# Transformer block with adaptive norm, gated convolution, differential attention and merge

A Trainium2 kernel in Tile, and a series of changes to it. Each change is traced through the code, then its result is given.

The kernel builds a list of steps with `do` and `use`, and `run_plan` walks it, issuing weight loads and splitting each weight piece into a `hi` and a `lo` part a few items ahead. Tokens are transposed on the tensor engine, and `spread_rows` multiplies `ones` by a `diag` tile to spread the row norms. `ada_items` computes the scale and shift vectors `scT` and `shT`, and `modulate` applies them to fill `H` and the context tiles. Keys, values, queries, convolution, attention, merge and output projection follow, with their matmuls going into eight PSUM banks of tag `bank`, evacuated by the scalar and vector engines. Order comes from tracked tile dependences and from the slots of each tag, which are handed out at first write in code order.

## The inputs

The reference program's inputs, by name, type and shape:

~~~text
x: float32 [1, 256, 2048]
c: float32 [1, 2048]
ctx: float32 [1, 256, 2048]
c_ctx: float32 [2048]
w_ada: float32 [1, 2048, 6144]
b_ada: float32 [1, 6144]
w_in: float32 [1, 2048, 12288]
conv_w: float32 [1, 3, 1024]
diff_lambda: float32 [1, 4, 64]
subln_w: float32 [1, 128]
w_out_a: float32 [1, 1024, 2048]
w_out_b: float32 [1, 1024, 2048]
w_o: float32 [1, 2048, 2048]
final_norm_w: float32 [2048]
~~~

## The kernel

This version passes the check below.

~~~python
import math
from contextlib import ExitStack
import numpy as np
import concourse.bass as bass
import concourse.tile as tile
from concourse import mybir
from concourse._compat import with_exitstack
F32 = mybir.dt.float32
F32R = mybir.dt.float32r
BF16 = mybir.dt.bfloat16
AF = mybir.ActivationFunctionType
ALU = mybir.AluOpType
AX = mybir.AxisListType
P = 128
D = 2048
T = 256
KT = D // P
GROUPS = [(0, 1), (1, 1), (2, 2), (4, 3), (7, 3), (10, 3), (13, 3)]
CONVW = 1024
NH = 8
HD = 64
A_XA, A_GB, A_GC, A_ZA = 0, 1024, 2048, 3072
Q_OFF, K_OFF, V_OFF, ZB_OFF, G_OFF = 4096, 5120, 6144, 7168, 8192
EPS = 1e-6
QK_SCALE = HD ** -0.5
LAM_INIT = 0.8 - 0.6 * math.exp(0.0)
C_ID, C_ONE, C_COS, C_SIN = 0, 128, 256, 512
C_ALL = 768
RAWB, ADAB, T1B = 6, 5, 5
AHEAD = 4
ATT0, ATTS = 1, 3
KEEP, LAG = 8, 2
WARM = 16
def shape_constants():
    f = np.float32
    rows = T // 64
    row = np.repeat(np.arange(rows, dtype=f), 64)
    col = np.tile(np.arange(64, dtype=f), rows)
    inv = np.power(f(10000.0), -np.arange(0, 32, 2, dtype=f) / f(32)).astype(f)
    ar, ac = row[:, None] * inv, col[:, None] * inv
    ang = np.concatenate([ar, ar, ac, ac], axis=-1).astype(f)
    cos, sin = np.cos(ang).astype(f), np.sin(ang).astype(f)
    sign = np.where((np.arange(64) % 32) < 16, f(-1), f(1))
    k = np.zeros((P, C_ALL), f)
    k[:, C_COS:C_COS + T] = np.concatenate([cos.T, cos.T], 0)
    k[:, C_SIN:C_SIN + T] = np.concatenate([(sin * sign).T, (sin * sign).T], 0)
    k[:, C_ONE:C_ONE + P] = 1.0
    k[:, C_ID:C_ID + P] = np.eye(P, dtype=f)
    return k
@with_exitstack
def block_kernel(ctx: ExitStack, tc: tile.TileContext, x, c, cx, c_ctx, w_ada, b_ada, w_in, conv_w,
                 diff_lambda, subln_w, w_out_a, w_out_b, w_o, final_w, consts, out):
    nc = tc.nc
    V, A, G, E = nc.vector, nc.scalar, nc.gpsimd, nc.tensor
    one = ctx.enter_context(tc.tile_pool(name="one", bufs=1))
    wp = ctx.enter_context(tc.tile_pool(name="wp", bufs=4))
    sm = ctx.enter_context(tc.tile_pool(name="sm", bufs=2))
    early = ExitStack()
    p1 = early.enter_context(tc.tile_pool(name="p1", bufs=2))
    ps = ctx.enter_context(tc.tile_pool(name="ps", bufs=8, space=bass.MemoryType.PSUM))
    def bank(name):
        return ps.tile([P, 512], F32, tag="bank", name=name)
    specs, made = {}, {}
    def later(name, shape, tag, dtype=F32):
        specs[name] = (shape, dtype, tag)
        def get():
            if name not in made:
                made[name] = one.tile(shape, dtype, tag=tag, name=name)
            return made[name]
        return get
    plan = []
    def do(fn, *args):
        plan.append((None, lambda _, fn=fn, args=args: fn(*args)))
    def use(spec, fn):
        plan.append((spec, fn))
    def split(raw, hi, lo):
        A.copy(hi, raw)
        V.tensor_tensor(lo, raw, hi.bitcast(F32), op=ALU.subtract)
    def piece(w, k0, nk, c0, name, dst=None):
        return (w, k0, nk, c0, 512, name, True, dst)
    def rawpiece(w, k0, nk, c0, width, name):
        return (w, k0, nk, c0, width, name, False, None)
    room = {True: RAWB, False: ADAB}
    def run_plan():
        loads = [s for s, _ in plan if s is not None]
        kind = [s[6] or s[3] >= 2 * D for s in loads]
        queue = {t: [n for n in range(len(loads)) if kind[n] == t] for t in (True, False)}
        open_, raws, parts = {True: 0, False: 0}, {}, {}
        state = {"split": 0}
        def advance(done):
            while True:
                n = state["split"]
                if n in raws and n < done + AHEAD:
                    name, two, dst = loads[n][5:]
                    if two:
                        nk = loads[n][2]
                        hi, lo = dst() if dst else (wp.tile([P, nk, 512], F32R, tag="hi", name=f"hi_{name}"),
                                                    wp.tile([P, nk, 512], F32R, tag="lo", name=f"lo_{name}"))
                        split(raws.pop(n), hi, lo)
                        parts[n] = (hi, lo)
                        open_[True] -= 1
                    else:
                        parts[n] = raws.pop(n)
                    state["split"] += 1
                    continue
                ready = [q[0] for t, q in queue.items() if q and open_[t] < room[t]]
                if not ready:
                    return
                n = min(ready)
                w, k0, nk, c0, width, name = loads[n][:6]
                pool, tag = (wp, "raw") if kind[n] else (p1, "ada")
                raw = pool.tile([P, nk, width], F32, tag=tag, name=f"raw_{name}", bufs=RAWB if pool is wp else ADAB)
                nc.sync.dma_start(raw, w[k0 * P:(k0 + nk) * P, c0:c0 + width].rearrange("(k p) n -> p k n", p=P))
                raws[n] = raw
                queue[kind[n]].pop(0)
                open_[kind[n]] += 1
        n = 0
        for spec, fn in plan:
            if spec is None:
                fn(None)
            else:
                advance(n)
                fn(parts.pop(n))
                if not spec[6]:
                    open_[kind[n]] -= 1
                n += 1
    cst = one.tile([P, C_ALL], F32, name="cst")
    nc.sync.dma_start(cst[:, 0:C_COS], consts[:, 0:C_COS])
    cosT, sinT = cst[:, C_COS:C_COS + T], cst[:, C_SIN:C_SIN + T]
    ones, ident = cst[:, C_ONE:C_ONE + P], cst[:, C_ID:C_ID + P]
    H = one.tile([P, KT, 2, T], F32R, name="H")
    hc = {}
    NV = 105
    vec = one.tile([P, P], F32, tag="kT0", name="vec")
    nc.sync.dma_start(vec[0:16, :], c.rearrange("b (k p) -> (b k) p", p=P))
    nc.sync.dma_start(vec[16:32, :], c_ctx.rearrange("(k p) -> k p", p=P))
    nc.sync.dma_start(vec[32:80, :], b_ada.rearrange("b (k p) -> (b k) p", p=P))
    nc.sync.dma_start(vec[80:104, :], conv_w.rearrange("b t (k p) -> (b t k) p", p=P))
    nc.sync.dma_start(vec[104:105, :], subln_w)
    csg = one.tile([P, 32], F32, name="csg")
    nlam = one.tile([P, 1], F32, name="nlam")
    G.memset(nlam, 1.0)
    A.activation(csg[:, 0:1], nlam, AF.Sigmoid)
    warm = bank("warm")
    for n in range(WARM):
        E.transpose(warm[:, 0:P], ident, ident)
    vt_ps = bank("vt_ps")
    E.transpose(vt_ps[:, :NV], vec[0:NV, :], ident[0:NV, 0:NV])
    vt = one.tile([P, NV], F32, name="vt")
    V.tensor_copy(vt, vt_ps[:, :NV])
    bT, convT = vt[:, 32:80], vt[:, 80:104]
    subT = one.tile([P, 1], F32, name="subT")
    V.tensor_scalar(subT, vt[:, 104:105], 1.0 - LAM_INIT, None, op0=ALU.mult)
    cT = one.tile([P, KT, 32], F32, name="cT")
    G.memset(cT, 0.0)
    A.activation(csg, vt[:, 0:32], AF.Sigmoid)
    A.activation(nlam, csg[:, 0:1], AF.Sqrt)
    V.tensor_tensor(cT[:, :, 0:2].rearrange("p k s -> p s k"), vt[:, 0:32].rearrange("p (s k) -> p s k", s=2),
                    csg.rearrange("p (s k) -> p s k", s=2), op=ALU.mult)
    def load_late():
        nc.sync.dma_start(cst[:, C_COS:C_ALL], consts[:, C_COS:C_ALL])
        dl = sm.tile([P, 4, HD], F32, tag="b2", name="dl")
        nc.sync.dma_start(dl, diff_lambda.rearrange("b f d -> b (f d)").broadcast_to([P, 4 * HD])
                          .rearrange("p (f d) -> p f d", d=HD))
        dl2 = dl.rearrange("p (a b) d -> p a b d", b=2)
        lam2 = sm.tile([P, 2], F32, tag="lam", name="lam2")
        V.tensor_tensor(dl2[:, :, 0, :], dl2[:, :, 0, :], dl2[:, :, 1, :], op=ALU.mult)
        V.tensor_reduce(lam2, dl2[:, :, 0, :], AX.X, ALU.add)
        A.activation(lam2, lam2, AF.Exp)
        V.tensor_tensor(nlam, lam2[:, 1:2], lam2[:, 0:1], op=ALU.subtract)
        V.tensor_scalar(nlam, nlam, -LAM_INIT, None, op0=ALU.add)
    def rstd_of(ssq, n, width, name):
        w = sm.tile([P, 4, width], F32, tag="rs", name=f"{name}_w")
        v, s, r, t = (w[:, i, :] for i in range(4))
        V.tensor_scalar(v, ssq, 1.0 / n, EPS, op0=ALU.mult, op1=ALU.add)
        A.activation(s, v, AF.Sqrt)
        V.reciprocal(r, s)
        V.tensor_tensor(t, r, r, op=ALU.mult)
        V.tensor_tensor(t, t, v, op=ALU.mult)
        V.tensor_scalar(t, t, -0.5, 1.5, op0=ALU.mult, op1=ALU.add)
        V.tensor_tensor(r, r, t, op=ALU.mult)
        return r
    XT = [one.tile([P, KT // 2, T], F32, tag=f"xt{n}", name=f"XT{n}") for n in range(4)]
    def xt(s, k, n):
        return XT[2 * s + k // 8][:, k % 8:k % 8 + n, :]
    half = D // 2
    xins = {}
    def load_tokens(s, t):
        for n in range(2):
            if s == 0:
                if n == 0:
                    whole = one.tile([P, 2, half], F32, tag=f"vv{t}", name=f"xin{s}{t}")
                xin = whole[:, n]
            else:
                pool, tag, bufs = ((wp, "raw", RAWB), (wp, "raw", RAWB), (p1, "ada", ADAB), (p1, "hctx", 2))[t * 2 + n]
                xin = pool.tile([P, half], F32, tag=tag, name=f"xin{s}{t}{n}", bufs=bufs)
            nc.sync.dma_start(xin, (x, cx)[s][0, t * P:(t + 1) * P, n * half:(n + 1) * half])
            xins[s, t, n] = xin
    rows = [sm.tile([P, T], F32, tag="t1", bufs=T1B, name=f"rstd{s}") for s in range(2)]
    stats = {}
    def transpose_tokens(s):
        ssq = sm.tile([P, 2, 2], F32, tag="ssq", name=f"ssq{s}")
        tot = sm.tile([P, 2], F32, tag="tot", name=f"tot{s}")
        for t in range(2):
            xin = [xins.pop((s, t, n)) for n in range(2)]
            junk = sm.tile([P, 2, half], BF16, tag="b4", name=f"junk{s}{t}")
            for g in range(KT // 4):
                pt = bank(f"xt_{s}{t}{g}")
                for i in range(4):
                    E.transpose(pt[:, i * P:(i + 1) * P], xin[g // 2][:, (g % 2 * 4 + i) * P:(g % 2 * 4 + i + 1) * P],
                                ident)
                A.copy(xt(s, g * 4, 4)[:, :, t * P:(t + 1) * P], pt.rearrange("p (k q) -> p k q", q=P))
            for n in range(2):
                V.scalar_tensor_tensor(junk[:, n], xin[n], 1.0, xin[n], op0=ALU.mult, op1=ALU.mult,
                                       accum_out=ssq[:, t, n:n + 1])
        V.tensor_tensor(tot, ssq[:, :, 0], ssq[:, :, 1], op=ALU.add)
        r = rstd_of(tot, D, 2, f"r{s}")
        diag = [sm.tile([P, P], F32, tag="b2", name=f"diag{s}{t}") for t in range(2)]
        for t in range(2):
            V.tensor_scalar(diag[t], ident, r[:, t:t + 1], None, op0=ALU.mult)
        stats[s] = diag
        if s:
            room.update({True: RAWB, False: ADAB})
    def spread_rows(s):
        pr = bank(f"rows{s}")
        for t in range(2):
            E.matmul(pr[:, t * P:(t + 1) * P], ones, stats[s][t], start=True, stop=True)
        A.copy(rows[s], pr[:, 0:T])
    def load_context():
        load_tokens(1, 0)
        load_tokens(1, 1)
    scT = one.tile([P, KT, 2], F32, name="scT")
    shT = one.tile([P, KT, 2], F32, name="shT")
    def ada_items(k0, nk, part):
        width = nk * P
        per = {1: 8, 2: 4, 3: 2, 4: 2}[nk]
        box = {}
        items = []
        def fn(kk):
            def f(raw):
                if kk == 0:
                    box["pa"] = bank(f"ada_{part}_{k0}")
                pa = box["pa"]
                for i in range(per):
                    k = kk + i
                    q = 32 * (k % 4)
                    E.matmul(pa[q:q + 32, 0:width], cT[:, k, :], raw[:, i, :], start=k < 4, stop=k >= KT - 4)
                if kk + per == KT:
                    box["row"] = sm.tile([P, width], F32, tag="b2", name=f"arow_{part}_{k0}")
                    A.copy(box["row"], pa[:, 0:width])
            return f
        def finish():
            row = box["row"]
            pt = bank(f"adat_{part}_{k0}")
            for i in range(nk):
                E.transpose(pt[:, i * P:(i + 1) * P], row[:, i * P:(i + 1) * P], ident)
            sums = sm.tile([P, nk, 2], F32, tag="adas", name=f"adas_{part}_{k0}")
            V.tensor_reduce(sums, pt[:, 0:width].rearrange("p (k j a) -> p k a j", j=4, a=32)[:, :, 0:2, :], AX.X, ALU.add)
            dst = (shT, scT)[part][:, k0:k0 + nk, :]
            b = bT[:, part * KT + k0:part * KT + k0 + nk].unsqueeze(2).broadcast_to([P, nk, 2])
            V.scalar_tensor_tensor(dst, sums, float(part), b, op0=ALU.add, op1=ALU.add)
        for kk in range(0, KT, per):
            items.append((rawpiece(w_ada[0], kk, per, part * D + k0 * P, width, f"ada{part}_{k0}_{kk}"), fn(kk)))
        return items, finish
    def modulate(k0, nk, streams=(0, 1)):
        for s in streams:
            hf = sm.tile([P, nk, T], F32, tag="b4", name=f"hf{k0}{s}")
            dst = H[:, k0:k0 + nk]
            if s:
                dst = p1.tile([P, nk, 2, T], F32R, tag="hctx", name=f"hctx{k0}")
                hc.update({k0 + i: dst[:, i] for i in range(nk)})
            for i in range(nk):
                sc, sh = scT[:, k0 + i, s:s + 1], shT[:, k0 + i, s:s + 1]
                hi, lo = dst[:, i, 0, :], dst[:, i, 1, :]
                V.scalar_tensor_tensor(hf[:, i, :], xt(s, k0 + i, 1)[:, 0, :], sc, rows[s], op0=ALU.mult, op1=ALU.mult)
                A.activation(hi, hf[:, i, :], AF.Identity, bias=sh)
                V.scalar_tensor_tensor(lo, hf[:, i, :], sh, hi.bitcast(F32), op0=ALU.add, op1=ALU.subtract)
    def cols_by_tokens(pb, parts, i, ct, m, first, last):
        hi, lo = parts
        cs = slice(ct * P, (ct + 1) * P)
        full = m.rearrange("p a t -> p (a t)")
        if first:
            E.matmul(pb, hi[:, i, cs], full, start=True, stop=False)
        E.matmul(pb[:, T:2 * T], lo[:, i, cs], m[:, 0, :], start=False, stop=first and last)
        if not first:
            E.matmul(pb, hi[:, i, cs], full, start=False, stop=last)
    kT = [later(f"kT{j}", [P, 4, 2, T], f"kT{j}") for j in range(2)]
    vv = [later(f"vv{j}", [P, 4, 512], f"vv{j}") for j in range(2)]
    def stream(s, k):
        return hc[k] if s else H[:, k]
    def cuts(k0, nk):
        return [(k, min(2, k0 + nk - k)) for k in range(k0, k0 + nk, 2)]
    def value_mms(pb, parts, i, b, k, first, last):
        hi, lo = parts
        ts = slice((b % 2) * P, (b % 2) * P + P)
        h = stream(b // 2, k)
        hh, hl = h[:, 0, ts], h[:, 1, ts]
        for n, (l, r) in enumerate(((hh, hi[:, i, :]), (hh, lo[:, i, :]), (hl, hi[:, i, :]))):
            E.matmul(pb, l, r, start=first and n == 0, stop=last and n == 2)
    def key_mms(pb, parts, i, ct, s, k, first, last):
        hi, lo = parts
        cs = slice(ct * P, (ct + 1) * P)
        h = stream(s, k)
        for n, (l, r) in enumerate(((hi, h[:, 0, :]), (hi, h[:, 1, :]), (lo, h[:, 0, :]))):
            E.matmul(pb[:, s * T:(s + 1) * T], l[:, i, cs], r, start=first and n == 0, stop=last and n == 2)
    def first_keys(parts, j, s):
        for ct in range(4):
            pb = bank(f"k_{j}{ct}{s}")
            key_mms(pb, parts, 0, ct, s, 0, True, True)
            A.copy(kT[j]()[:, ct, s, :], pb[:, s * T:(s + 1) * T])
    def first_values(parts, j, s):
        for b in (2 * s, 2 * s + 1):
            pb = bank(f"v_{j}{b}")
            value_mms(pb, parts, 0, b, 0, True, True)
            A.copy(vv[j]()[:, b, :], pb)
    def key_steps(k0, nk, j):
        box, held, last = {}, [], k0 + nk
        def step(kk, per, s, ct):
            parts = held[(kk - k0) // 2]
            if (s, kk) == (0, k0):
                box[ct] = bank(f"k{k0}_{j}{ct}")
            for i in range(per):
                key_mms(box[ct], parts, i, ct, s, kk + i, kk + i == k0, kk + i == last - 1)
            if s and kk + per == last:
                dst = kT[j]()[:, ct].rearrange("p s t -> p (s t)")
                V.tensor_tensor(dst, box[ct], dst, op=ALU.add)
        out = []
        for kk, per in cuts(k0, nk):
            out.append((piece(w_in[0], kk, per, K_OFF + j * 512, f"k{j}_{kk}"), held.append))
            out += [(None, lambda _, a=(kk, per, 0, ct): step(*a)) for ct in range(4)]
        for ct in range(4):
            out += [(None, lambda _, a=(kk, per, 1, ct): step(*a)) for kk, per in cuts(k0, nk)]
        return out
    def value_steps(k0, nk, j):
        box, held = {}, []
        def step(kk, per, b):
            if kk == k0:
                box[b] = bank(f"v{k0}_{j}{b}")
            for i in range(per):
                value_mms(box[b], held[-1], i, b, kk + i, kk + i == k0, kk + i == k0 + nk - 1)
            if kk + per == k0 + nk:
                dst = vv[j]()[:, b, :]
                V.tensor_tensor(dst, box[b], dst, op=ALU.add)
        out = []
        for kk, per in cuts(k0, nk):
            out.append((piece(w_in[0], kk, per, V_OFF + j * 512, f"v{j}_{kk}"), held.append))
            out += [(None, lambda _, a=(kk, per, b): step(*a)) for b in range(4)]
        return out
    def joined(pb, name, dst=None):
        half = sm.tile([P, T], F32, tag="t1", bufs=T1B, name=f"half_{name}")
        A.copy(half, pb[:, T:2 * T])
        full = sm.tile([P, T], F32, tag="t1", bufs=T1B, name=f"full_{name}") if dst is None else dst
        V.tensor_tensor(full, pb[:, 0:T], half, op=ALU.add)
        return full
    def project_items(w, c0, nk, mov, evac, name):
        box = {}
        def fn(kk):
            def f(parts):
                for ct in range(4):
                    if kk == 0:
                        box[ct] = bank(f"{name}_{ct}")
                    for i in range(2):
                        cols_by_tokens(box[ct], parts, i, ct, mov(kk + i), kk + i == 0, kk + i == nk - 1)
                    if kk + 2 == nk:
                        evac(ct, box[ct])
            return f
        return [(piece(w, kk, 2, c0, f"{name}_{kk}"), fn(kk)) for kk in range(0, nk, 2)]
    def h_lat(k):
        return H[:, k]
    def rope(dst, t, name):
        sh = sm.tile([P, T], F32, tag="t1", bufs=T1B, name=f"rope_{name}")
        V.stream_shuffle(sh, t, [i ^ 16 for i in range(32)])
        V.tensor_tensor(sh, sh, sinT, op=ALU.mult)
        V.tensor_tensor(dst, t, cosT, op=ALU.mult)
        V.tensor_tensor(dst, dst, sh, op=ALU.add)
    late = {}
    def open_late():
        late["M"] = ctx.enter_context(tc.tile_pool(name="p2", bufs=1)).tile([P, KT, 2, T], F32R, name="M")
    for t in range(2):
        load_tokens(0, t)
    room.update({True: RAWB - 2, False: ADAB - 1})
    do(transpose_tokens, 0)
    (scale, scale_end), (shift, shift_end) = ada_items(*GROUPS[0], 1), ada_items(*GROUPS[0], 0)
    for n, it in enumerate(scale + shift):
        use(*it)
        if n == 0:
            do(load_context)
            do(spread_rows, 0)
        if n == len(scale):
            do(scale_end)
    do(shift_end)
    do(modulate, 0, 1, (0,))
    held = []
    for n, (off, j) in enumerate(((K_OFF, 0), (K_OFF, 1), (V_OFF, 0), (V_OFF, 1))):
        def first(parts, f=(first_keys, first_values)[n // 2], j=j):
            f(parts, j, 0)
            held.append((f, parts, j))
        use(piece(w_in[0], 0, 1, off + j * 512, f"first{n}"), first)
    do(transpose_tokens, 1)
    def first_context():
        for f, parts, j in held:
            f(parts, j, 1)
    (scale, scale_end), (shift, shift_end) = ada_items(*GROUPS[1], 1), ada_items(*GROUPS[1], 0)
    for n, it in enumerate(scale + shift):
        use(*it)
        if n == 0:
            do(spread_rows, 1)
            do(modulate, 0, 1, (1,))
        if n == len(scale):
            do(scale_end)
    do(shift_end)
    do(modulate, *GROUPS[1])
    do(first_context)
    for n, g in enumerate(GROUPS[1:]):
        nxt, tails = [], {}
        if n + 2 < len(GROUPS):
            (scale, scale_end), (shift, shift_end) = ada_items(*GROUPS[n + 2], 1), ada_items(*GROUPS[n + 2], 0)
            nxt = scale + shift
        kv = key_steps(*g, 0) + key_steps(*g, 1) + value_steps(*g, 0) + value_steps(*g, 1)
        done, total = 0, len(nxt)
        for i, it in enumerate(kv):
            use(*it)
            for f in tails.pop(i, []):
                do(*f)
            while done < total and done * (len(kv) - KEEP) < total * (i + 1):
                use(*nxt[done])
                done += 1
                if done == len(scale):
                    tails[i + LAG] = [(scale_end,)]
                if done == total:
                    tails[i + LAG] = [(shift_end,), (modulate, *GROUPS[n + 2])]
        assert not tails
    do(load_late)
    do(early.close)
    do(open_late)
    def rope_k(h):
        kl = kT[h // 4]()[:, h % 4, 0, :]
        rope(kl, kl, f"k{h}")
    qT = later("qT", [P, NH, T], "xt0")
    def q_evac(j):
        def f(ct, pb):
            h = j * 4 + ct
            rope(qT()[:, h, :], joined(pb, f"q{h}"), f"q{h}")
        return f
    for j in range(2):
        for n, it in enumerate(project_items(w_in[0], Q_OFF + j * 512, KT, h_lat, q_evac(j), f"q{j}")):
            use(*it)
            if n >= 2 and n % 2 == 0 or n == 7:
                do(rope_k, j * 4 + min(n // 2 - 1, 3) + (n == 7))
    def osb(t):
        return qT().rearrange("p h (t e) -> p t h e", e=P)[:, t]
    att = {}
    def scores(h, t):
        n = f"{h}{t}"
        e = sm.tile([P, 2, 512], F32, tag="b4", name=f"e{n}")
        sums = sm.tile([P, 2], F32, tag="sums", name=f"sums{n}")
        mx = sm.tile([P, 2], F32, tag="mx", name=f"mx{n}")
        for m in range(2):
            sc = bank(f"sc{n}{m}")
            rows = slice(m * HD, (m + 1) * HD)
            E.matmul(sc, qT()[rows, h, t * P:(t + 1) * P], kT[h // 4]()[rows, h % 4, :, :].rearrange("p s t -> p (s t)"),
                     start=True, stop=True)
            V.tensor_reduce(mx[:, m:m + 1], sc, AX.X, ALU.max)
            V.tensor_scalar(mx[:, m:m + 1], mx[:, m:m + 1], -QK_SCALE, None, op0=ALU.mult)
            A.activation(e[:, m, :], sc, AF.Exp, bias=mx[:, m:m + 1], scale=QK_SCALE, accum_out=sums[:, m:m + 1])
        r = sm.tile([P, 2], F32, tag="rr", name=f"rr{n}")
        V.reciprocal(r, sums)
        V.tensor_scalar(r[:, 1:2], r[:, 1:2], nlam, None, op0=ALU.mult)
        V.tensor_scalar(e[:, 1, :], e[:, 1, :], r[:, 1:2], None, op0=ALU.mult)
        V.scalar_tensor_tensor(e[:, 0, :], e[:, 0, :], r[:, 0:1], e[:, 1, :], op0=ALU.mult, op1=ALU.add)
        att[h, t] = e
    def probs_t(h, t):
        n = f"{h}{t}"
        e = att[h, t]
        tp = bank(f"aT{n}")
        for kb in range(4):
            E.transpose(tp[:, kb * P:(kb + 1) * P], e[:, 0, kb * P:(kb + 1) * P], ident)
        aT = sm.tile([P, 4, P], F32, tag="b2", name=f"aT{n}")
        A.copy(aT, tp.rearrange("p (k q) -> p k q", q=P))
        att[h, t] = aT
    def mix(h, t):
        aT = att.pop((h, t))
        po = bank(f"o{h}{t}")
        for kb in range(4):
            E.matmul(po[:, 0:P], aT[:, kb, :], vv[h // 4]()[:, kb, (h % 4) * P:(h % 4 + 1) * P], start=kb == 0, stop=kb == 3)
        V.tensor_copy(osb(t)[:, h, :], po[:, 0:P])
    U = [later(f"U{j}", [P, 4, 2, T], f"xt{2 + j}", F32R) for j in range(2)]
    ya_all = later("ya", [P, 8, T], "xt1")
    def conv_items(j):
        def ya(ct):
            return ya_all()[:, j * 4 + ct, :]
        def xa(ct, pb):
            joined(pb, f"xa{j}{ct}", ya(ct))
        def gc(ct, pb):
            t = joined(pb, f"gc{j}{ct}")
            u = sm.tile([P, T + 2], F32, tag="t1", bufs=T1B, name=f"u{j}{ct}")
            V.memset(u[:, 0:T + 2:T + 1], 0.0)
            V.tensor_tensor(u[:, 1:T + 1], t, ya(ct), op=ALU.mult)
            w = [convT[:, tap * 8 + j * 4 + ct:tap * 8 + j * 4 + ct + 1] for tap in range(3)]
            y = ya(ct)
            V.tensor_scalar(y, u[:, 0:T], w[0], None, op0=ALU.mult)
            V.scalar_tensor_tensor(y, u[:, 1:T + 1], w[1], y, op0=ALU.mult, op1=ALU.add)
            V.scalar_tensor_tensor(y, u[:, 2:T + 2], w[2], y, op0=ALU.mult, op1=ALU.add)
        def gb(ct, pb):
            t = joined(pb, f"gb{j}{ct}")
            V.tensor_tensor(ya(ct), t, ya(ct), op=ALU.mult)
        def za(ct, pb):
            t = joined(pb, f"za{j}{ct}")
            sg = sm.tile([P, T], F32, tag="t1", bufs=T1B, name=f"zas{j}{ct}")
            A.activation(sg, t, AF.Sigmoid)
            V.tensor_tensor(t, t, sg, op=ALU.mult)
            V.tensor_tensor(ya(ct), t, ya(ct), op=ALU.mult)
            split(ya(ct), U[j]()[:, ct, 0, :], U[j]()[:, ct, 1, :])
        items = []
        for off, f, nm in ((A_XA, xa, "xa"), (A_GC, gc, "gc"), (A_GB, gb, "gb"), (A_ZA, za, "za")):
            items += project_items(w_in[0], off + j * 512, KT, h_lat, f, f"{nm}{j}")
        return items
    units = [(h, t) for h in range(NH) for t in range(2)]
    stages = {}
    for n, u in enumerate(units):
        for lag, f in ((0, scores), (2, probs_t), (3, mix)):
            stages.setdefault(ATT0 + ATTS * n + lag, []).insert(0, (f, u))
    for n, it in enumerate(conv_items(0) + conv_items(1)):
        use(*it)
        for f, u in stages.pop(n, []):
            do(f, *u)
    for n in sorted(stages):
        for f, u in stages[n]:
            do(f, *u)
    zs = later("zs", [P, NH, T], "vv1")
    def zb_evac(j):
        def f(ct, pb):
            h = j * 4 + ct
            t = joined(pb, f"zb{h}")
            sg = sm.tile([P, T], F32, tag="t1", bufs=T1B, name=f"zbs{h}")
            A.activation(sg, t, AF.Sigmoid)
            V.scalar_tensor_tensor(zs()[:, h, :], t, subT, sg, op0=ALU.mult, op1=ALU.mult)
        return f
    OB = [later(f"OB{j}", [P, 4, 2, T], f"kT{j}", F32R) for j in range(2)]
    def head_norm(t):
        sq = sm.tile([P, NH, P], F32, tag="b4", name=f"osq{t}")
        V.tensor_tensor(sq, osb(t), osb(t), op=ALU.mult)
        ssq = sm.tile([P, NH], F32, tag="ossq", name=f"ossq{t}")
        V.tensor_reduce(ssq, sq, AX.X, ALU.add)
        r = rstd_of(ssq, P, NH, f"ro{t}")
        V.tensor_tensor(osb(t), osb(t), r.unsqueeze(2).broadcast_to([P, NH, P]), op=ALU.mult)
    def head_out(h):
        tp = bank(f"oT{h}")
        for t in range(2):
            E.transpose(tp[:, t * P:(t + 1) * P], osb(t)[:, h, :], ident)
        g = sm.tile([P, T], F32, tag="t1", bufs=T1B, name=f"og{h}")
        V.tensor_tensor(g, tp[:, 0:T], zs()[:, h, :], op=ALU.mult)
        split(g, OB[h // 4]()[:, h % 4, 0, :], OB[h // 4]()[:, h % 4, 1, :])
    for j in range(2):
        for n, it in enumerate(project_items(w_in[0], ZB_OFF + j * 512, KT, h_lat, zb_evac(j), f"zb{j}")):
            use(*it)
            if j == 0 and n in (2, 4):
                do(head_norm, n // 2 - 1)
            if j == 1 and n in (1, 3, 5, 7):
                do(head_out, n // 2)
    gm = later("gm", [P, 8, T], "xt1")
    def merge_items(j):
        def gate(ct, pb):
            A.activation(gm()[:, ct, :], joined(pb, f"g{j}{ct}"), AF.Sigmoid)
        def first(ct, pb):
            V.tensor_tensor(gm()[:, 4 + ct, :], joined(pb, f"y{j}{ct}"), gm()[:, ct, :], op=ALU.mult)
        def second(ct, pb):
            t = joined(pb, f"z{j}{ct}")
            V.tensor_tensor(t, t, gm()[:, ct, :], op=ALU.mult)
            V.tensor_tensor(t, t, gm()[:, 4 + ct, :], op=ALU.add)
            M = late["M"]
            split(t, M[:, j * 4 + ct, 0, :], M[:, j * 4 + ct, 1, :])
        return (project_items(w_in[0], G_OFF + j * 512, KT, h_lat, gate, f"ga{j}")
                + project_items(w_out_a[0], j * 512, 8, lambda k: U[k // 4]()[:, k % 4], first, f"ya{j}")
                + project_items(w_in[0], G_OFF + D + j * 512, KT, h_lat, gate, f"gb{j}")
                + project_items(w_out_b[0], j * 512, 8, lambda k: OB[k // 4]()[:, k % 4], second, f"yb{j}"))
    gate_bc = later("gate_bc", [P, D], "vv0")
    fw = later("fw", [P, D], "xt0")
    def load_rows():
        nc.sync.dma_start(gate_bc(), b_ada[:, 2 * D:3 * D].broadcast_to([P, D]))
        nc.sync.dma_start(fw(), final_w.unsqueeze(0).broadcast_to([P, D]))
    do(load_rows)
    def gate_items(j):
        box = {}
        def fn(kk):
            def f(raw):
                if kk == 0:
                    box["acc"] = sm.tile([P, 512], F32, tag="b2", name=f"gacc{j}")
                acc = box["acc"]
                for i in range(2):
                    cs = cT[:, kk + i, 0:1]
                    if kk + i == 0:
                        V.tensor_scalar(acc, raw[:, i, :], cs, None, op0=ALU.mult)
                    else:
                        V.scalar_tensor_tensor(acc, raw[:, i, :], cs, acc, op0=ALU.mult, op1=ALU.add)
                if kk + 2 == KT:
                    pg = bank(f"gbc{j}")
                    E.matmul(pg, ones, acc, start=True, stop=True)
                    gsl = gate_bc()[:, j * 512:(j + 1) * 512]
                    V.tensor_tensor(gsl, pg, gsl, op=ALU.add)
            return f
        return [(rawpiece(w_ada[0], kk, 2, 2 * D + j * 512, 512, f"gate{j}_{kk}"), fn(kk)) for kk in range(0, KT, 2)]
    for j in range(4):
        gi = gate_items(j)
        for n, it in enumerate(merge_items(j)):
            use(*it)
            if j == 0 and n in (1, 3, 5, 7):
                do(head_out, 4 + n // 2)
            if n % 3 == 2:
                use(*gi.pop(0))
        assert not gi
    yo = [later(f"yo{t}", [P, D], ("xt1", "vv1")[t]) for t in range(2)]
    fss = [one.tile([P, 4], F32, name=f"fssq{t}") for t in range(2)]
    def load_residual(t):
        nc.sync.dma_start(yo[t](), x[0, t * P:(t + 1) * P, :])
    for t in range(2):
        do(load_residual, t)
    def out_mm(pb, t, k, hi, lo, i):
        ts = slice(t * P, (t + 1) * P)
        hh, hl = late["M"][:, k, 0, ts], late["M"][:, k, 1, ts]
        for n, (l, r) in enumerate(((hh, hi), (hh, lo), (hl, hi))):
            E.matmul(pb, l, r[:, i, :], start=k == 0 and n == 0, stop=k == KT - 1 and n == 2)
    def out_evac(pb, j, t):
        cs = slice(j * 512, (j + 1) * 512)
        g = sm.tile([P, 512], F32, tag="b2", name=f"fg{j}{t}")
        V.tensor_tensor(g, pb, gate_bc()[:, cs], op=ALU.mult)
        V.tensor_tensor(yo[t]()[:, cs], yo[t]()[:, cs], g, op=ALU.add)
        A.activation(g, yo[t]()[:, cs], AF.Square, accum_out=fss[t][:, j:j + 1])
        V.tensor_tensor(yo[t]()[:, cs], yo[t]()[:, cs], fw()[:, cs], op=ALU.mult)
    def out_items(j):
        box = {}
        def fn(kk):
            def f(parts):
                hi, lo = parts
                for t in range(2):
                    if kk == 0:
                        box[t] = bank(f"f{j}{t}")
                    for i in range(2):
                        out_mm(box[t], t, kk + i, hi, lo, i)
                    if kk + 2 == KT:
                        out_evac(box[t], j, t)
            return f
        return [(piece(w_o[0], kk, 2, j * 512, f"o{j}_{kk}"), fn(kk)) for kk in range(0, KT, 2)]
    def finish(t):
        tot = sm.tile([P, 1], F32, tag="ssq", name=f"ftot{t}")
        V.tensor_reduce(tot, fss[t], AX.X, ALU.add)
        r = rstd_of(tot, D, 1, f"rf{t}")
        for q in range(4):
            cs = slice(q * 512, (q + 1) * 512)
            if q % 2:
                A.mul(yo[t]()[:, cs], yo[t]()[:, cs], r)
            else:
                V.tensor_scalar(yo[t]()[:, cs], yo[t]()[:, cs], r, None, op0=ALU.mult)
            nc.sync.dma_start(out[0, t * P:(t + 1) * P, cs], yo[t]()[:, cs])
    def last_items(j):
        hi_all = H.rearrange("p k a t -> p k (a t)")
        held = []
        pb = [None, None]
        def fn(kk):
            def f(parts):
                held.append((kk, parts))
                if kk == 0:
                    pb[0] = bank(f"f{j}0")
                for i in range(2):
                    out_mm(pb[0], 0, kk + i, *parts, i)
                if kk + 2 == KT:
                    out_evac(pb[0], j, 0)
                    pb[1] = bank(f"f{j}1")
                    for k2, p2 in held:
                        for i in range(2):
                            out_mm(pb[1], 1, k2 + i, *p2, i)
                    finish(0)
                    out_evac(pb[1], j, 1)
                    finish(1)
            return f
        return [(piece(w_o[0], kk, 2, j * 512, f"o{j}_{kk}",
                       lambda kk=kk: (hi_all[:, kk:kk + 2, :],
                                      (U + OB)[kk // 4]().rearrange("p k a t -> p k (a t)")[:, kk % 4:kk % 4 + 2, :])),
                 fn(kk))
                for kk in range(0, KT, 2)]
    for j in range(3):
        for it in out_items(j):
            use(*it)
    for it in last_items(3):
        use(*it)
    run_plan()
_INS = ['x', 'c', 'ctx', 'c_ctx', 'w_ada', 'b_ada', 'w_in', 'conv_w', 'diff_lambda', 'subln_w',
        'w_out_a', 'w_out_b', 'w_o', 'final_norm_w']
def kernel(**inputs):
    import concourse.bacc as _bacc
    from concourse.bass_utils import run_bass_kernel_spmd as _run
    nc = _bacc.Bacc("TRN2", target_bir_lowering=False, num_devices=1)
    arrays, args = {}, []
    given = {n: np.ascontiguousarray(inputs[n]) for n in _INS} | {"consts": shape_constants()}
    for name, a in given.items():
        arrays[f"in_{name}_dram"] = a
        args.append(nc.dram_tensor(f"in_{name}_dram", a.shape, mybir.dt.from_np(a.dtype), kind="ExternalInput").ap())
    args.append(nc.dram_tensor("out_0_dram", (1, T, D), F32, kind="ExternalOutput").ap())
    with tile.TileContext(nc) as tc:
        block_kernel(tc, *args)
    r = _run(nc, [arrays], core_ids=[0])
    return r.results[0]["out_0_dram"]
~~~

## The check

Each version is built for the chip and then run in the instruction-level simulator with its race detector on. The run must end, and the outputs must be finite and agree with the reference within bounds. A version can fail by a data race (a PSUM bank conflict among them), a semaphore race, a deadlock, NaN or inf, wrong values, a read of memory that it has not written, or a refusal by the build. The simulator fills memory that was never written with NaN and refuses most reads of bytes that still belong to an earlier tile. Tile gives a tile its slot at its first write; tiles of one tag take their slots in the order in which the code first writes them, while other ready work may be reordered; a deadlock over slots is found when the kernel is built.

## Change 1, to the kernel above

~~~diff
--- before.py
+++ after.py
@@ -29,7 +29,7 @@
 RAWB, ADAB, T1B = 6, 5, 5
 AHEAD = 4
 ATT0, ATTS = 1, 3
-KEEP, LAG = 8, 2
+KEEP = 8
 WARM = 16
 def shape_constants():
     f = np.float32
@@ -246,22 +246,21 @@
                     q = 32 * (k % 4)
                     E.matmul(pa[q:q + 32, 0:width], cT[:, k, :], raw[:, i, :], start=k < 4, stop=k >= KT - 4)
                 if kk + per == KT:
-                    box["row"] = sm.tile([P, width], F32, tag="b2", name=f"arow_{part}_{k0}")
-                    A.copy(box["row"], pa[:, 0:width])
+                    row = sm.tile([P, width], F32, tag="b2", name=f"arow_{part}_{k0}")
+                    V.tensor_copy(row, pa[:, 0:width])
+                    pt = bank(f"adat_{part}_{k0}")
+                    for i in range(nk):
+                        E.transpose(pt[:, i * P:(i + 1) * P], row[:, i * P:(i + 1) * P], ident)
+                    sums = sm.tile([P, nk, 2], F32, tag="adas", name=f"adas_{part}_{k0}")
+                    V.tensor_reduce(sums, pt[:, 0:width].rearrange("p (k j a) -> p k a j", j=4, a=32)[:, :, 0:2, :],
+                                    AX.X, ALU.add)
+                    dst = (shT, scT)[part][:, k0:k0 + nk, :]
+                    b = bT[:, part * KT + k0:part * KT + k0 + nk].unsqueeze(2).broadcast_to([P, nk, 2])
+                    V.scalar_tensor_tensor(dst, sums, float(part), b, op0=ALU.add, op1=ALU.add)
             return f
-        def finish():
-            row = box["row"]
-            pt = bank(f"adat_{part}_{k0}")
-            for i in range(nk):
-                E.transpose(pt[:, i * P:(i + 1) * P], row[:, i * P:(i + 1) * P], ident)
-            sums = sm.tile([P, nk, 2], F32, tag="adas", name=f"adas_{part}_{k0}")
-            V.tensor_reduce(sums, pt[:, 0:width].rearrange("p (k j a) -> p k a j", j=4, a=32)[:, :, 0:2, :], AX.X, ALU.add)
-            dst = (shT, scT)[part][:, k0:k0 + nk, :]
-            b = bT[:, part * KT + k0:part * KT + k0 + nk].unsqueeze(2).broadcast_to([P, nk, 2])
-            V.scalar_tensor_tensor(dst, sums, float(part), b, op0=ALU.add, op1=ALU.add)
         for kk in range(0, KT, per):
             items.append((rawpiece(w_ada[0], kk, per, part * D + k0 * P, width, f"ada{part}_{k0}_{kk}"), fn(kk)))
-        return items, finish
+        return items
     def modulate(k0, nk, streams=(0, 1)):
         for s in streams:
             hf = sm.tile([P, nk, T], F32, tag="b4", name=f"hf{k0}{s}")
@@ -380,15 +379,11 @@
         load_tokens(0, t)
     room.update({True: RAWB - 2, False: ADAB - 1})
     do(transpose_tokens, 0)
-    (scale, scale_end), (shift, shift_end) = ada_items(*GROUPS[0], 1), ada_items(*GROUPS[0], 0)
-    for n, it in enumerate(scale + shift):
-        use(*it)
+    for n, (spec, fn) in enumerate(ada_items(*GROUPS[0], 1) + ada_items(*GROUPS[0], 0)):
+        use(spec, fn)
         if n == 0:
             do(load_context)
             do(spread_rows, 0)
-        if n == len(scale):
-            do(scale_end)
-    do(shift_end)
     do(modulate, 0, 1, (0,))
     held = []
     for n, (off, j) in enumerate(((K_OFF, 0), (K_OFF, 1), (V_OFF, 0), (V_OFF, 1))):
@@ -400,36 +395,26 @@
     def first_context():
         for f, parts, j in held:
             f(parts, j, 1)
-    (scale, scale_end), (shift, shift_end) = ada_items(*GROUPS[1], 1), ada_items(*GROUPS[1], 0)
-    for n, it in enumerate(scale + shift):
+    for n, it in enumerate(ada_items(*GROUPS[1], 1) + ada_items(*GROUPS[1], 0)):
         use(*it)
         if n == 0:
             do(spread_rows, 1)
             do(modulate, 0, 1, (1,))
-        if n == len(scale):
-            do(scale_end)
-    do(shift_end)
     do(modulate, *GROUPS[1])
     do(first_context)
     for n, g in enumerate(GROUPS[1:]):
-        nxt, tails = [], {}
+        nxt = []
         if n + 2 < len(GROUPS):
-            (scale, scale_end), (shift, shift_end) = ada_items(*GROUPS[n + 2], 1), ada_items(*GROUPS[n + 2], 0)
-            nxt = scale + shift
+            nxt = ada_items(*GROUPS[n + 2], 1) + ada_items(*GROUPS[n + 2], 0)
         kv = key_steps(*g, 0) + key_steps(*g, 1) + value_steps(*g, 0) + value_steps(*g, 1)
         done, total = 0, len(nxt)
         for i, it in enumerate(kv):
             use(*it)
-            for f in tails.pop(i, []):
-                do(*f)
             while done < total and done * (len(kv) - KEEP) < total * (i + 1):
                 use(*nxt[done])
                 done += 1
-                if done == len(scale):
-                    tails[i + LAG] = [(scale_end,)]
                 if done == total:
-                    tails[i + LAG] = [(shift_end,), (modulate, *GROUPS[n + 2])]
-        assert not tails
+                    do(modulate, *GROUPS[n + 2])
     do(load_late)
     do(early.close)
     do(open_late)
~~~

The change drops `LAG` and `finish`, so the last item of each `ada_items` group also does the transposes and the writes of `scT` or `shT`, with the `row` copy on the vector engine. Two things are to be checked: whether each `row` can get a `b2` slot after the `diag` tiles, and whether `scT` and `shT` are written before every `modulate` that reads them.

Pool `sm` has `bufs=2`, so `b2` has two slots, which `transpose_tokens(0)` fills with `diag00` and `diag01`. In `GROUPS[0]` `per` is 8, so each part has two items and only the one at `kk = 8` writes `row`. Between the two scale items stands `do(spread_rows, 0)`, whose matmuls into bank `rows0` are the only reads of the `diag` tiles. `rows0` is first written before `adat_1_0`, so those reads wait for no `row`. They free both slots for `arow_1_0` and `arow_0_0`, each read by transposes inside its own item. `diag10` and `diag11` come next, and `spread_rows(1)` stands one item before `arow_1_1`.

The last item of part 1 writes columns `k0:k0 + nk` of `scT`, and that of part 0 those of `shT`. For groups 0 and 1 `modulate` follows all four items. For groups 2 to 6 it is queued at `done == total`. The `while` test becomes `done < total` when `i + 1` is `len(kv) - KEEP`, 20 of 28 or 48 of 56 entries, so every item runs.

Verdict: it passes the check.

Result: the version passed the check.

## Change 2, on top of change 1

~~~diff
--- before.py
+++ after.py
@@ -29,7 +29,7 @@
 RAWB, ADAB, T1B = 6, 5, 5
 AHEAD = 4
 ATT0, ATTS = 1, 3
-KEEP = 8
+KEEP = 2
 WARM = 16
 def shape_constants():
     f = np.float32
@@ -312,39 +312,38 @@
             pb = bank(f"v_{j}{b}")
             value_mms(pb, parts, 0, b, 0, True, True)
             A.copy(vv[j]()[:, b, :], pb)
-    def key_steps(k0, nk, j):
-        box, held, last = {}, [], k0 + nk
-        def step(kk, per, s, ct):
-            parts = held[(kk - k0) // 2]
-            if (s, kk) == (0, k0):
-                box[ct] = bank(f"k{k0}_{j}{ct}")
-            for i in range(per):
-                key_mms(box[ct], parts, i, ct, s, kk + i, kk + i == k0, kk + i == last - 1)
-            if s and kk + per == last:
-                dst = kT[j]()[:, ct].rearrange("p s t -> p (s t)")
-                V.tensor_tensor(dst, box[ct], dst, op=ALU.add)
-        out = []
-        for kk, per in cuts(k0, nk):
-            out.append((piece(w_in[0], kk, per, K_OFF + j * 512, f"k{j}_{kk}"), held.append))
-            out += [(None, lambda _, a=(kk, per, 0, ct): step(*a)) for ct in range(4)]
-        for ct in range(4):
-            out += [(None, lambda _, a=(kk, per, 1, ct): step(*a)) for kk, per in cuts(k0, nk)]
-        return out
-    def value_steps(k0, nk, j):
-        box, held = {}, []
-        def step(kk, per, b):
-            if kk == k0:
-                box[b] = bank(f"v{k0}_{j}{b}")
-            for i in range(per):
-                value_mms(box[b], held[-1], i, b, kk + i, kk + i == k0, kk + i == k0 + nk - 1)
-            if kk + per == k0 + nk:
-                dst = vv[j]()[:, b, :]
-                V.tensor_tensor(dst, box[b], dst, op=ALU.add)
-        out = []
-        for kk, per in cuts(k0, nk):
-            out.append((piece(w_in[0], kk, per, V_OFF + j * 512, f"v{j}_{kk}"), held.append))
-            out += [(None, lambda _, a=(kk, per, b): step(*a)) for b in range(4)]
-        return out
+    def key_items(k0, nk, j):
+        held, last = [], k0 + nk
+        def fn(kk, per):
+            def f(parts):
+                held.append((kk, per, parts))
+                for s, todo in ((0, held[-1:]), (1, held if kk + per == last else [])):
+                    for k1, n1, p1_ in todo:
+                        for ct in range(4):
+                            if (s, k1) == (0, k0):
+                                box[ct] = bank(f"k{k0}_{j}{ct}")
+                            for i in range(n1):
+                                key_mms(box[ct], p1_, i, ct, s, k1 + i, k1 + i == k0, k1 + i == last - 1)
+                            if s and k1 + n1 == last:
+                                dst = kT[j]()[:, ct].rearrange("p s t -> p (s t)")
+                                V.tensor_tensor(dst, box[ct], dst, op=ALU.add)
+            return f
+        box = {}
+        return [(piece(w_in[0], kk, per, K_OFF + j * 512, f"k{j}_{kk}"), fn(kk, per)) for kk, per in cuts(k0, nk)]
+    def value_items(k0, nk, j):
+        box = {}
+        def fn(kk, per):
+            def f(parts):
+                for b in range(4):
+                    if kk == k0:
+                        box[b] = bank(f"v{k0}_{j}{b}")
+                    for i in range(per):
+                        value_mms(box[b], parts, i, b, kk + i, kk + i == k0, kk + i == k0 + nk - 1)
+                    if kk + per == k0 + nk:
+                        dst = vv[j]()[:, b, :]
+                        V.tensor_tensor(dst, box[b], dst, op=ALU.add)
+            return f
+        return [(piece(w_in[0], kk, per, V_OFF + j * 512, f"v{j}_{kk}"), fn(kk, per)) for kk, per in cuts(k0, nk)]
     def joined(pb, name, dst=None):
         half = sm.tile([P, T], F32, tag="t1", bufs=T1B, name=f"half_{name}")
         A.copy(half, pb[:, T:2 * T])
@@ -385,13 +384,13 @@
             do(load_context)
             do(spread_rows, 0)
     do(modulate, 0, 1, (0,))
+    do(transpose_tokens, 1)
     held = []
     for n, (off, j) in enumerate(((K_OFF, 0), (K_OFF, 1), (V_OFF, 0), (V_OFF, 1))):
         def first(parts, f=(first_keys, first_values)[n // 2], j=j):
             f(parts, j, 0)
             held.append((f, parts, j))
         use(piece(w_in[0], 0, 1, off + j * 512, f"first{n}"), first)
-    do(transpose_tokens, 1)
     def first_context():
         for f, parts, j in held:
             f(parts, j, 1)
@@ -406,15 +405,15 @@
         nxt = []
         if n + 2 < len(GROUPS):
             nxt = ada_items(*GROUPS[n + 2], 1) + ada_items(*GROUPS[n + 2], 0)
-        kv = key_steps(*g, 0) + key_steps(*g, 1) + value_steps(*g, 0) + value_steps(*g, 1)
-        done, total = 0, len(nxt)
+        kv = key_items(*g, 0) + key_items(*g, 1) + value_items(*g, 0) + value_items(*g, 1)
+        per = -(-len(nxt) // (len(kv) - KEEP))
         for i, it in enumerate(kv):
             use(*it)
-            while done < total and done * (len(kv) - KEEP) < total * (i + 1):
-                use(*nxt[done])
-                done += 1
-                if done == total:
-                    do(modulate, *GROUPS[n + 2])
+            mine, nxt = nxt[:per], nxt[per:]
+            for a in mine:
+                use(*a)
+            if mine and not nxt:
+                do(modulate, *GROUPS[n + 2])
     do(load_late)
     do(early.close)
     do(open_late)
~~~

The change replaces `key_steps` and `value_steps` with per-piece `key_items` and `value_items`, spreads the modulation items by a fixed count, and moves `transpose_tokens(1)` ahead of the first pieces. Two things are to be checked: whether no `b2` tile is first written between `diag10`/`diag11` and `spread_rows(1)`, and whether each bank's `s=0` sums are complete before its `s=1` group starts.

`transpose_tokens(1)` writes `diag10` and `diag11` into the `b2` slots freed by the transposes that read `arow_1_0` and `arow_0_0`. The four first pieces come next: they write `hi`, `lo`, banks, `kT` and `vv`, none of tag `b2`. Item 0 of `GROUPS[1]` ends at `kk + per` = 8, short of `KT` = 16, so it writes no `row`. `spread_rows(1)` then reads both `diag` tiles, one item before `arow_1_1`.

A key bank keeps `s=0` in columns 0 to 255 and `s=1` in columns 256 to 511 of one 2 KiB bank. The Trainium skill's page "PSUM — Partial Sum Buffer" says that a group's opening matmul clears the written bits of its whole bank on the quadrants it writes. In `f` the `s=0` pass covers `held[-1:]` for all four `ct`, and `s=1` gets a non-empty list only at `kk + per == last`, after that pass. In a three-chunk group a bank takes nine `s=0` matmuls, then nine for `s=1`, so no partial sum loses its bits.

Verdict: it passes the check.

Result: the version passed the check.

## Change 3, on top of change 2

~~~diff
--- before.py
+++ after.py
@@ -141,9 +141,6 @@
     nlam = one.tile([P, 1], F32, name="nlam")
     G.memset(nlam, 1.0)
     A.activation(csg[:, 0:1], nlam, AF.Sigmoid)
-    warm = bank("warm")
-    for n in range(WARM):
-        E.transpose(warm[:, 0:P], ident, ident)
     vt_ps = bank("vt_ps")
     E.transpose(vt_ps[:, :NV], vec[0:NV, :], ident[0:NV, 0:NV])
     vt = one.tile([P, NV], F32, name="vt")
~~~

The change removes the `warm` bank and the loop of `WARM` transposes written into it ahead of the transpose into `vt_ps`. Two things are to be checked: whether every PSUM column that is read, starting with `vt_ps[:, :NV]`, is written by an instruction that remains, and whether the transpose into `vt_ps` still waits for the loads of `ident` and `vec`.

`E.transpose(vt_ps[:, :NV], vec[0:NV, :], ident[0:NV, 0:NV])` turns 105 rows of 128 values into 128 partitions of 105 columns, the region that `V.tensor_copy(vt, vt_ps[:, :NV])` reads. No remaining line names `warm`. Other banks are filled by their own users: each `xt_` bank by four transposes of 128 columns, `rows0` by two matmuls that make up `pr[:, 0:T]`, each `ada_` bank by matmuls at `q` = 0, 32, 64 and 96. Those `ada_` sums open with `start` true in every quadrant, so none relies on earlier bank contents.

`ident` is `cst[:, 0:128]`, loaded with `consts[:, 0:C_COS]`. `vec` comes from five loads of 16, 16, 48, 24 and 1 rows, 105 in all. The transpose names both tiles as operands, so its waits come from its own accesses, not from the removed loop. Any effect of the loop on the PE clock, which the Trainium skill's page "TensorE: Matmul & The Clock Gate" ties to recent activity, changes time and no value.

Verdict: it passes the check.

Result: the version passed the check.

## Change 4, to the kernel above

~~~diff
--- before.py
+++ after.py
@@ -386,9 +386,6 @@
         if n == 0:
             do(load_context)
             do(spread_rows, 0)
-        if n == len(scale):
-            do(scale_end)
-    do(shift_end)
     do(modulate, 0, 1, (0,))
     held = []
     for n, (off, j) in enumerate(((K_OFF, 0), (K_OFF, 1), (V_OFF, 0), (V_OFF, 1))):
@@ -406,9 +403,6 @@
         if n == 0:
             do(spread_rows, 1)
             do(modulate, 0, 1, (1,))
-        if n == len(scale):
-            do(scale_end)
-    do(shift_end)
     do(modulate, *GROUPS[1])
     do(first_context)
     for n, g in enumerate(GROUPS[1:]):
~~~

The change removes the `scale_end` and `shift_end` calls from the modulation loops of `GROUPS[0]` and `GROUPS[1]`, leaving their items and `modulate` calls in place. Two things are to be checked: whether columns 0 and 1 of `scT` and `shT` are written before `modulate` reads them, and whether the `b2` slots of these groups' `arow` tiles are released for later tiles.

`scT` and `shT` are `one` tiles without a memset, and only the last line of `finish` writes them, on columns `k0:k0 + nk`. With four calls gone, `finish` runs for `GROUPS[2]` to `GROUPS[6]`, columns 2 to 15. `do(modulate, 0, 1, (0,))` is still in the plan. Its first `V.scalar_tensor_tensor` reads `scT[:, k0 + i, s:s + 1]` with `k0 + i` = 0 and `s` = 0, which nothing has written.

Column 1, read by `modulate(*GROUPS[1])`, is a second fault. It is met later, because its `hf` follows that of column 0 in tag `b4`, and tiles of one tag are first written in code order. `shT` is unwritten as well, but the activation with `bias=sh` reads it only once `hf` exists.

The four `arow` tiles of these groups are each written by one `A.copy` and read by nothing. A release waits for a tile's accessors, so both `b2` slots come free after the copies, and `spread_rows` still reads each `diag` pair before the next `arow`. No slot is stuck, so the build completes and the read of `scT` fails.

Verdict: it reads memory that it has not written, or goes out of bounds.

Result: the version read memory that it had not written, or went out of bounds.

~~~text
RuntimeError: Attempt to read data for sbuf tensor scT_117 (id: 20) accessed memory that's uninitialized
~~~

## Change 5, on top of change 2

~~~diff
--- before.py
+++ after.py
@@ -30,7 +30,6 @@
 AHEAD = 4
 ATT0, ATTS = 1, 3
 KEEP = 2
-WARM = 16
 def shape_constants():
     f = np.float32
     rows = T // 64
@@ -141,9 +140,6 @@
     nlam = one.tile([P, 1], F32, name="nlam")
     G.memset(nlam, 1.0)
     A.activation(csg[:, 0:1], nlam, AF.Sigmoid)
-    warm = bank("warm")
-    for n in range(WARM):
-        E.transpose(warm[:, 0:P], ident, ident)
     vt_ps = bank("vt_ps")
     E.transpose(vt_ps[:, :NV], vec[0:NV, :], ident[0:NV, 0:NV])
     vt = one.tile([P, NV], F32, name="vt")
@@ -197,38 +193,31 @@
             nc.sync.dma_start(xin, (x, cx)[s][0, t * P:(t + 1) * P, n * half:(n + 1) * half])
             xins[s, t, n] = xin
     rows = [sm.tile([P, T], F32, tag="t1", bufs=T1B, name=f"rstd{s}") for s in range(2)]
-    stats = {}
-    def transpose_tokens(s):
-        ssq = sm.tile([P, 2, 2], F32, tag="ssq", name=f"ssq{s}")
-        tot = sm.tile([P, 2], F32, tag="tot", name=f"tot{s}")
-        for t in range(2):
-            xin = [xins.pop((s, t, n)) for n in range(2)]
-            junk = sm.tile([P, 2, half], BF16, tag="b4", name=f"junk{s}{t}")
-            for g in range(KT // 4):
-                pt = bank(f"xt_{s}{t}{g}")
-                for i in range(4):
-                    E.transpose(pt[:, i * P:(i + 1) * P], xin[g // 2][:, (g % 2 * 4 + i) * P:(g % 2 * 4 + i + 1) * P],
-                                ident)
-                A.copy(xt(s, g * 4, 4)[:, :, t * P:(t + 1) * P], pt.rearrange("p (k q) -> p k q", q=P))
-            for n in range(2):
-                V.scalar_tensor_tensor(junk[:, n], xin[n], 1.0, xin[n], op0=ALU.mult, op1=ALU.mult,
-                                       accum_out=ssq[:, t, n:n + 1])
-        V.tensor_tensor(tot, ssq[:, :, 0], ssq[:, :, 1], op=ALU.add)
-        r = rstd_of(tot, D, 2, f"r{s}")
-        diag = [sm.tile([P, P], F32, tag="b2", name=f"diag{s}{t}") for t in range(2)]
-        for t in range(2):
-            V.tensor_scalar(diag[t], ident, r[:, t:t + 1], None, op0=ALU.mult)
-        stats[s] = diag
-        if s:
-            room.update({True: RAWB, False: ADAB})
-    def spread_rows(s):
-        pr = bank(f"rows{s}")
-        for t in range(2):
-            E.matmul(pr[:, t * P:(t + 1) * P], ones, stats[s][t], start=True, stop=True)
-        A.copy(rows[s], pr[:, 0:T])
+    def prepare_tokens(s, t):
+        xin = [xins.pop((s, t, n)) for n in range(2)]
+        for g in range(KT // 4):
+            pt = bank(f"xt_{s}{t}{g}")
+            for i in range(4):
+                E.transpose(pt[:, i * P:(i + 1) * P], xin[g // 2][:, (g % 2 * 4 + i) * P:(g % 2 * 4 + i + 1) * P], ident)
+            A.copy(xt(s, g * 4, 4)[:, :, t * P:(t + 1) * P], pt.rearrange("p (k q) -> p k q", q=P))
+        junk = sm.tile([P, 2, half], BF16, tag="b4", name=f"junk{s}{t}")
+        ssq = sm.tile([P, 2], F32, tag="ssq", name=f"ssq{s}{t}")
+        for n in range(2):
+            V.scalar_tensor_tensor(junk[:, n], xin[n], 1.0, xin[n], op0=ALU.mult, op1=ALU.mult, accum_out=ssq[:, n:n + 1])
+        V.tensor_tensor(ssq[:, 0:1], ssq[:, 0:1], ssq[:, 1:2], op=ALU.add)
+        r = rstd_of(ssq[:, 0:1], D, 1, f"r{s}{t}")
+        diag = sm.tile([P, P], F32, tag="b2", name=f"diag{s}{t}")
+        V.tensor_scalar(diag, ident, r, None, op0=ALU.mult)
+        pr = bank(f"rows{s}{t}")
+        E.matmul(pr[:, 0:P], ones, diag, start=True, stop=True)
+        V.tensor_copy(rows[s][:, t * P:(t + 1) * P], pr[:, 0:P])
     def load_context():
         load_tokens(1, 0)
         load_tokens(1, 1)
+    def prepare_context():
+        prepare_tokens(1, 0)
+        prepare_tokens(1, 1)
+        room.update({True: RAWB, False: ADAB})
     scT = one.tile([P, KT, 2], F32, name="scT")
     shT = one.tile([P, KT, 2], F32, name="shT")
     def ada_items(k0, nk, part):
@@ -377,30 +366,28 @@
     for t in range(2):
         load_tokens(0, t)
     room.update({True: RAWB - 2, False: ADAB - 1})
-    do(transpose_tokens, 0)
+    for t in range(2):
+        do(prepare_tokens, 0, t)
     for n, (spec, fn) in enumerate(ada_items(*GROUPS[0], 1) + ada_items(*GROUPS[0], 0)):
         use(spec, fn)
         if n == 0:
             do(load_context)
-            do(spread_rows, 0)
     do(modulate, 0, 1, (0,))
-    do(transpose_tokens, 1)
+    do(prepare_context)
     held = []
     for n, (off, j) in enumerate(((K_OFF, 0), (K_OFF, 1), (V_OFF, 0), (V_OFF, 1))):
         def first(parts, f=(first_keys, first_values)[n // 2], j=j):
             f(parts, j, 0)
             held.append((f, parts, j))
         use(piece(w_in[0], 0, 1, off + j * 512, f"first{n}"), first)
+    do(modulate, 0, 1, (1,))
     def first_context():
         for f, parts, j in held:
             f(parts, j, 1)
-    for n, it in enumerate(ada_items(*GROUPS[1], 1) + ada_items(*GROUPS[1], 0)):
+    for it in ada_items(*GROUPS[1], 1) + ada_items(*GROUPS[1], 0):
         use(*it)
-        if n == 0:
-            do(spread_rows, 1)
-            do(modulate, 0, 1, (1,))
+    do(first_context)
     do(modulate, *GROUPS[1])
-    do(first_context)
     for n, g in enumerate(GROUPS[1:]):
         nxt = []
         if n + 2 < len(GROUPS):
~~~

The change removes the warm-up transposes, merges `transpose_tokens` and `spread_rows` into a per-tile `prepare_tokens`, and reorders the context modulation and `first_context`. Two things are to be checked: whether each `diag` tile's `b2` slot can be released before a later `b2` tile needs it, and whether `hc[0]` is written and the four held `hi`/`lo` pairs are still valid when `first_context` reads them.

Tag `b2` has two slots, written in the order `diag00`, `diag01`, `arow_1_0`, `arow_0_0`, `diag10`, `diag11`, `arow_1_1`, `arow_0_1`. Each `diag` is read only by `E.matmul(pr[:, 0:P], ones, diag, start=True, stop=True)` in its own call. That matmul opens bank `rows{s}{t}` ahead of every later `xt_` and `adat_` bank, and its operands are only `ones` and `diag`. It therefore waits for no later `b2` tile. Each `arow` is released by the transposes of its own item.

`do(modulate, 0, 1, (1,))` now follows the first pieces and precedes `first_context`. It enters `hctx0` as `hc[0]`, using column 0 of `scT` and `shT` and `rows[1]`, whose two 128-column halves `prepare_context` has filled. The held pairs occupy all four `hi` and `lo` slots. Load 12, `k0_1`, is the fifth pair; its split is written from `advance(9)`, ahead of `first_context`, and waits for the last read of `hi_first0` there. `first_context` uses no tile of load 12, so that wait ends, and no held pair is overwritten early.

Verdict: it passes the check.

Result: the version passed the check.
